# A change to a kernel

A Trainium2 kernel in Tile. Each change is traced through the code before it is run; then its result is given, and at the end why.

## The inputs

From the reference program:

~~~python
D_MODEL = 1024
BATCH = 1
SEQ = 512
DEPTH = 1
HG_WIDTH = D_MODEL // 2
HG_HEAD_DIM = 128
HG_HEADS = HG_WIDTH // HG_HEAD_DIM
ML_WIDTH = D_MODEL - HG_WIDTH
ML_V_DIM = 128
ML_HEADS = ML_WIDTH // ML_V_DIM
ML_QK_DIM = ML_V_DIM // 2
D_MIX = HG_WIDTH + ML_WIDTH
CONV_WIDTH = 4
D_FF = 2816
CHUNK = 64
EPS = 1e-6
SPLIT_SIZES = (HG_WIDTH, HG_WIDTH, HG_WIDTH, HG_WIDTH,
               ML_HEADS * ML_QK_DIM, ML_HEADS * ML_QK_DIM,
               ML_WIDTH, ML_WIDTH,
               ML_HEADS, ML_HEADS)
D_IN = 4 * HG_WIDTH + 2 * ML_HEADS * ML_QK_DIM + 2 * ML_WIDTH + 2 * ML_HEADS
PLE_DIM = 256
FFN_RES_WEIGHT = 0.5
NORM_EPS = 1e-6
Q_BLOCK = 128
MLA_HEADS = 8
MLA_NOPE = 64
MLA_ROPE = 32
MLA_QK = MLA_NOPE + MLA_ROPE
MLA_V = 64
Q_LORA = 384
KV_LORA = 256
ROPE_BASE = 10000.0
SB_HEADS = 8
SB_HEAD_DIM = 64
SB_WIDTH = SB_HEADS * SB_HEAD_DIM
MLA_WIDTH = MLA_HEADS * MLA_V
COL_CQ = Q_LORA
COL_CKV = KV_LORA
COL_KROPE = MLA_ROPE
COL_SB = 3 * SB_WIDTH
def setup_inputs(seed=0):
    out = dict(first_inputs(seed))
    for name, value in second_inputs(seed + 1).items():
        if name != "x":
            out[name + "_2"] = value
    return out
def setup_inputs(seed=0):
    import zlib
    import numpy as np
    out = dict(_drawn_inputs(seed))
    spreads = {}
    factors = {'conv_b': 4.801,
     'ffn1_norm_2': 8.0,
     'mix_norm_2': 8.0,
     'q_latent_norm_2': 8.0,
     'kv_latent_norm_2': 8.0,
     'q_head_norm_2': 8.0,
     'k_head_norm_2': 8.0,
     'ffn2_norm_2': 23.198,
     'ple_norm_2': 64.0,
     'p_2': 2.772,
     'w_ple_gate_2': 4.148,
     'w_ple_proj_2': 2.77}
    for name, (base, spread) in spreads.items():
        noise = np.random.default_rng([zlib.crc32(name.encode()), seed]).standard_normal(out[name].shape)
        drawn = base * np.exp(spread * noise) if base else spread * noise
        out[name] = __import__('jax').numpy.asarray(drawn.astype(out[name].dtype))
    for name, factor in factors.items():
        out[name] = (out[name] * factor).astype(out[name].dtype)
    return out
~~~

## The kernel

This version passes the check below. Parts that the changes do not touch are left out, as marked.

~~~python
import math
from contextlib import ExitStack
import numpy as np
import concourse.bass as bass
import concourse.tile as tile
from concourse import mybir
from concourse._compat import with_exitstack
F32 = mybir.dt.float32
F32R = mybir.dt.float32r
BF16 = mybir.dt.bfloat16
I32 = mybir.dt.int32
AF = mybir.ActivationFunctionType
ALU = mybir.AluOpType
AX = mybir.AxisListType
P = 128
T = 512
NT = T // P
D = 1024
KD = D // P
DFF = 2816
KF = DFF // P
EPS = 1e-6
HALVES = (slice(0, 256), slice(256, 512))
ALL = slice(0, 512)
FIRST = (0, DFF, P, DFF + P)
NM = 4
NF = 6
TWO_PI = 2 * math.pi
TWO_PI_PARTS = (6.28125, 0.0019350051879882812, TWO_PI - 6.28125 - 0.0019350051879882812)
INV_FREQ = np.float32(10000.0) ** (-np.arange(0, 32, 2, dtype=np.float32) / np.float32(32))
# ... lines 31 to 38 left out
def block_kernel(ctx, tc, I, out):
    nc = tc.nc
    PSUM = bass.MemoryType.PSUM
    const = ctx.enter_context(tc.tile_pool(name="const", bufs=1))
    act = ctx.enter_context(tc.tile_pool(name="act", bufs=72))
    wraw = ctx.enter_context(tc.tile_pool(name="wraw", bufs=3))
    whi = ctx.enter_context(tc.tile_pool(name="whi", bufs=4))
    wlo = ctx.enter_context(tc.tile_pool(name="wlo", bufs=4))
    tiny = ctx.enter_context(tc.tile_pool(name="tiny", bufs=2))
    banks = {}
    def psum_pools(**spec):
        if "stack" in banks:
            banks["stack"].close()
        st = banks["stack"] = ExitStack()
        banks["nm"] = spec["m"]
        for tag, n in spec.items():
            banks[tag] = st.enter_context(tc.tile_pool(name="ps" + tag, bufs=n, space=PSUM, reuse_waits="tile"))
    psum_pools(m=NF, x=8 - NF)
    ctx.callback(lambda: banks["stack"].close())
    V, S, G, M = nc.vector, nc.scalar, nc.gpsimd, nc.tensor
    def blocks_(a):
        return a.rearrange("p (c n) -> p c n", n=P)
    group = {"load": None, "ins": [], "name": None}
    after = mybir.DependencyInfo(mybir.DependencyClass.NoSync, mybir.DependencyReason.DATA)
    def table(name):
        ld = S.preload_act_table_set(name).ins
        for i in group["ins"]:
            tc.add_manual_dep(ld, i, after, reason="table")
        group["load"], group["ins"], group["name"] = ld.name, [], name
    def use(name):
        if group["name"] != name:
            table(name)
    def lut(out, in_, func, **kw):
        i = S.activation(out, in_, func, **kw).ins
        tc.add_manual_dep(i, group["load"], after, reason="table")
        group["ins"].append(i.name)
    def in_turn(prev, i):
        if prev is not None:
            tc.add_manual_dep(i.ins, prev, after, reason="turn")
        return i.ins.name
    def A(name, dt=F32, shape=(P, T)):
        return act.tile(list(shape), dt, tag="a", name=name)
    def ps(name):
        return banks["m"].tile([P, T], F32, tag="m", name=name)
    def px(name, tag="x"):
        return banks[tag].tile([P, T], F32, tag=tag, name=name)
    x_in = I["x"].rearrange("a t d -> (a t) d")
    xt = {}
    def load_x(ts, h):
        for t in ts:
            xt[t, h] = A(f"xt{t}{h}")
            nc.sync.dma_start(out=xt[t, h], in_=x_in[t * P:(t + 1) * P, h * T:(h + 1) * T])
    def const_tile(name, shape, dt=F32, value=None):
        t = const.tile(list(shape), dt, name=name)
        if value is not None:
            G.memset(t, value)
        return t
    ident = const_tile("ident", (P, P), value=1.0)
    G.affine_select(out=ident, in_=ident, pattern=[[-1, P]], compare_op=ALU.is_equal, fill=0.0, base=0,
                    channel_multiplier=1)
    ones, eps = const_tile("ones", (P, 1), value=1.0), const_tile("eps", (P, 1), value=EPS)
    rows = {}
    pcols = []
    def load_rows(names, tag, eng):
        prow = A("prow" + tag, F32, (P, P))
        n0 = 0
        for name in names:
            ap = I[name]
            if len(ap.shape) == 3:
                ap = ap.rearrange("a b c -> (a b) c")
            n = ap.shape[0] * ap.shape[1] // P
            eng.dma_start(out=prow[n0:n0 + n, :], in_=ap.rearrange("a (k p) -> (a k) p", p=P))
            rows[name] = (tag, n0)
            n0 += n
        o = px("pcol" + tag)
        M.transpose(o[:, 0:n0], prow[0:n0, :], ident[0:n0, 0:n0])
        pc = const.tile([P, n0], F32, name="pcol" + tag)
        V.tensor_copy(pc, o[:, 0:n0])
        rows[tag] = pc
    def cols(name, k0, n):
        tag, o = rows[name]
        return rows[tag][:, o + k0:o + k0 + n]
    def col(name, i=0, k=0, n=1):
        return cols(name, i * n + k, 1)
# ... lines 123 to 130 left out
    hgain, hg32 = const_tile("hgain", (P, 2)), const_tile("hg32", (P, 2, 32))
    invf, posf = const_tile("invf", (P, 16)), const_tile("posf", (P, NT))
    posi = const_tile("posi", (P, NT), I32)
    rtab = const_tile("rtab", (P, 2, 2, NT, 32))
    lmask = {}
    mpos = mposb.rearrange("p (o n) -> p o n", o=1).to_broadcast([P, NT, P])
    def late_constants():
        load_rows(["norm_post", "ffn1_norm_2", "mix_norm_2", "ffn2_norm_2", "ple_norm_2", "hgrn_norm", "mlstm_norm",
                   "conv_w", "conv_b", "hgrn_lb_logits", "q_latent_norm_2", "kv_latent_norm_2"], "b", nc.gpsimd)
        for i, j in ((0, 0), (1, 2)):
            V.tensor_scalar(gph[:, i * KD:(i + 1) * KD], cols("norm_post", j * KD, KD), 0.5, None, ALU.mult)
        V.tensor_copy(identb, ident)
        ii, jj, xx, gt_ = (A(f"ix{i}", I32, (P, P)) for i in range(4))
        G.iota(ii, pattern=[[0, P]], base=0, channel_multiplier=1)
        G.iota(jj, pattern=[[1, P]], base=0, channel_multiplier=0)
        V.tensor_tensor(xx, ii, jj, ALU.bitwise_xor)
        V.tensor_tensor(gt_, jj, ii, ALU.is_gt)
        for lev in (8, 4, 2, 1, 0):
            mk = const.tile([P, P], I32, name=f"lm{lev}")
            if lev:
                V.scalar_tensor_tensor(mk, xx, 2 * lev, gt_, ALU.is_lt, ALU.mult)
            else:
                V.tensor_tensor(mk, ii, jj, ALU.is_equal)
            lmask[lev] = mk.rearrange("p (o n) -> p o n", o=1).to_broadcast([P, NT, P])
        tmpc = A("tmpc", F32, (P, P))
        V.tensor_tensor(tmpc, jj, ii, ALU.is_gt)
        V.tensor_scalar(nts, tmpc, -1e30, None, ALU.mult)
        V.tensor_scalar(nst, tmpc, 1e30, -1e30, ALU.mult, ALU.add)
        V.tensor_tensor(mposb, ii, jj, ALU.is_gt)
        V.tensor_scalar(mposb, mposb, 1e30, None, ALU.mult)
        V.tensor_tensor(tmpc, ii, jj, ALU.is_ge)
        V.tensor_scalar(ntrir, tmpc, -1.0, None, ALU.mult)
        V.tensor_copy(nonesr, nones)
        V.tensor_copy(identr, ident[:, 0:4])
        G.memset(rst, 1.0)
        G.memset(blocks_(rst)[:, :, 0:1], 0.0)
# ... lines 167 to 170 left out
        for j, name in enumerate(("q_head_norm_2", "k_head_norm_2")):
            nc.gpsimd.dma_start(out=hgain[0:64, j:j + 1], in_=I[name][:, 0:64].rearrange("a p -> p a"))
            nc.gpsimd.dma_start(out=hg32[:, j, :], in_=I[name][:, 64:96].to_broadcast([P, 32]))
        for j in range(16):
            G.memset(invf[:, j:j + 1], float(INV_FREQ[j]))
        nc.gpsimd.dma_start(out=posi, in_=I["positions_2"].rearrange("a (c p) -> p (a c)", p=P))
        V.tensor_copy(posf, posi)
        ang, rn, rni = A("ang", F32, (P, 2, NT, 16)), A("rn", F32, (P, 2, NT, 16)), A("rni", I32, (P, 2, NT, 16))
        for t in range(NT):
            V.tensor_scalar(ang[:, 1, t, :], invf, posf[:, t:t + 1], None, ALU.mult)
# ... lines 181 to 191 left out
        for j in range(2):
            g1, g2 = (hg32[:, j, o:o + 16].rearrange("p (t n) -> p t n", t=1).to_broadcast([P, NT, 16]) for o in (0, 16))
            V.tensor_tensor(rtab[:, j, 0, :, 0:16], ang[:, 0], g1, ALU.mult)
            V.tensor_tensor(rtab[:, j, 0, :, 16:32], ang[:, 0], g2, ALU.mult)
            V.scalar_tensor_tensor(rtab[:, j, 1, :, 0:16], ang[:, 1], -1.0, g2, ALU.mult, ALU.mult)
            V.tensor_tensor(rtab[:, j, 1, :, 16:32], ang[:, 1], g1, ALU.mult)
    def wpiece(src, nk, ncol, name):
        raw = wraw.tile([P, nk, ncol], F32, tag="raw", name=name + "_r", padded_shape=None)
        nc.sync.dma_start(out=raw, in_=src.rearrange("(k p) c -> p k c", p=P))
        hi = whi.tile([P, nk, ncol], F32R, tag="hi", name=name + "_h")
        lo = wlo.tile([P, nk, ncol], F32R, tag="lo", name=name + "_l")
        S.activation(hi, raw, AF.Copy)
        V.tensor_tensor(lo, raw, hi.bitcast(F32), ALU.subtract)
        return [(hi[:, k, :], lo[:, k, :]) for k in range(nk)]
    def wcols(w, nk, c0, name, ncol=P):
        r = []
        for k0 in range(0, nk, KD):
            n = min(KD, nk - k0)
            r += wpiece(w[k0 * P:(k0 + n) * P, c0:c0 + ncol], n, ncol, f"{name}_{k0}")
        return r
    def mm3(o, w, u, first, last):
        M.matmul(o, w[0], u[0], start=first, stop=False)
        M.matmul(o, w[0], u[1], start=False, stop=False)
        issued["last"] = M.matmul(o, w[1], u[0], start=False, stop=last).ins.name
    issued = {}
    def lin_narrow(raw, n, us, R, name):
        ws = whi.tile([P, KD, 2 * n], F32R, tag="hi", name=name + "_h")
# ... lines 219 to 221 left out
        for k in range(KD):
            wide = lambda: M.matmul(o[0:2 * n, :], ws[:, k, :], us[k][0], start=k == 0, stop=k == KD - 1)
            if k == 0:
                wide()
            M.matmul(o[0:n, :], ws[:, k, 0:n], us[k][1], start=False, stop=False)
            if k > 0:
                wide()
        a, b = (A(f"{name}_{i}", shape=(n, T)) for i in range(2))
        V.tensor_tensor(a, o[0:n, :], R[0:n, :], ALU.mult)
        V.tensor_tensor(b, o[n:2 * n, :], R[n:2 * n, :], ALU.mult)
        V.tensor_tensor(a, a, b, ALU.add)
        return a
    def lin(w, c0, us, name):
        if (w.tensor.name, c0) in issued:
            return issued.pop((w.tensor.name, c0))
        n = len(us)
        ws = wcols(w, n, c0, name)
        o = ps(name + "_p")
        for k in range(n):
            mm3(o, ws[k], us[k], k == 0, k == n - 1)
        return o
    def lin_ahead(w, cs, ws, us, name):
        n = len(us)
        os = [ps(f"{name}_{c}_p") for c in cs]
        issued.update({(w.tensor.name, c): o for c, o in zip(cs, os)})
        for sl in HALVES:
            for k in range(n):
                for o, wk in zip(os, ws):
                    mm3(o[:, sl], wk[k], [u[:, sl] for u in us[k]], k == 0, k == n - 1)
                yield
    def split(src, name, g=None, into=None, sl=ALL, turn=None, shape=(P, T)):
        hi, lo = into or (A(name + "_h", F32R, shape), A(name + "_l", F32R, shape))
        h, l = hi[:, sl], lo[:, sl]
        if g is None:
            S.activation(h, src, AF.Copy)
            i = V.tensor_tensor(l, src, h.bitcast(F32), ALU.subtract)
        else:
            S.activation(h, src, AF.Copy, scale=g)
            i = V.scalar_tensor_tensor(l, src, g, h.bitcast(F32), ALU.mult, ALU.subtract)
        if turn is not None:
            turn[0] = in_turn(turn[0], i)
        return hi, lo
    def rsqrt_newton(v, n, name):
        y = tiny.tile([P, n], F32, tag="rs_y", name=name + "_y")
        t = tiny.tile([P, n], F32, tag="rs_t", name=name + "_t")
        yi = y.bitcast(I32)
        V.tensor_scalar(yi, v.bitcast(I32), 1, None, ALU.logical_shift_right)
        V.tensor_scalar(yi, yi, -1.0, float(0x5F3759DF), ALU.mult, ALU.add)
        for _ in range(4):
            V.scalar_tensor_tensor(t, y, -0.5, y, ALU.mult, ALU.mult)
            V.tensor_tensor(t, t, v, ALU.mult)
            V.scalar_tensor_tensor(y, t, 1.5, y, ALU.add, ALU.mult)
        return y
    def colsum(parts, o, blocks=range(NT), behind=None):
        for i, c in enumerate(blocks):
            for j, a in enumerate(parts):
                m = M.matmul(o[:, i:i + 1], a[:, c * P:(c + 1) * P], ones, start=j == 0, stop=j == len(parts) - 1)
                in_turn(behind, m)
    def token_rs(parts, n, name, blocks=range(NT), o=None, behind=None):
        if o is None:
            o = px(name + "_ss")
        nb = len(blocks)
        colsum(parts, o, blocks, behind)
        v, y, t = (tiny.tile([P, nb], F32, tag="rs_" + i, name=f"{name}_{i}") for i in "vyt")
# ... lines 286 to 292 left out
    def spread(r, name, o=None):
        if o is None:
            o = px(name + "_sp")
        for c in range(r.shape[1]):
            M.transpose(o[:, c * P:(c + 1) * P], r[:, c:c + 1].to_broadcast([P, P]), ident)
        return o
    class Squares:
        def __init__(self, n, name):
            self.n, self.name = n, name
            self.parts = [A(name + "_acc"), A(name + "_last")]
        def add(self, src, k, sl=ALL):
            acc, q = self.parts
            if k == 0:
                S.activation(acc[:, sl], src, AF.Square)
            elif k == self.n - 1:
                S.activation(q[:, sl], src, AF.Square)
            else:
                q = A(f"{self.name}_sq{k}_{sl.start}")
                S.activation(q[:, sl], src, AF.Square)
                G.tensor_tensor(acc[:, sl], acc[:, sl], q[:, sl], ALU.add)
    class Normed:
        def __init__(self, g, name):
            self.g, self.name = g, name
            self.us = [(A(f"{name}_u{k}h", F32R), A(f"{name}_u{k}l", F32R)) for k in range(KD)]
            self.sq = Squares(KD, name)
        def chunk(self, x, k, sl=ALL, turn=None):
            split(x[k][:, sl], None, self.g(k), self.us[k], sl, turn)
            self.sq.add(x[k][:, sl], k, sl)
        def factor(self):
            acc, q = self.sq.parts
            V.tensor_tensor(acc, acc, q, ALU.add)
            r = token_rs([acc], D, self.name)
            R = A(self.name + "_R")
            V.tensor_copy(R, spread(r, self.name))
            return self.us, R, r
# ... lines 328 to 341 left out
        def out_half(i):
            for m in last:
                o = ps(f"{name}o{m}{i}_p")[:, 0:256]
                for k in range(n):
                    mm3(o, ws[m][k], [u[:, HALVES[i]] for u in us[k]], k == 0, k == n - 1)
                sq.add(o, m, HALVES[i])
                S.activation(ys[m][:, HALVES[i]], o, AF.Copy, scale=post(m))
        def factor(i):
            r = token_rs(sq.parts, D, f"{name}p{i}", range(2 * i, 2 * i + 2), stats[i][:, 256:])
            spread(r, f"{name}p{i}", stats[i])
# ... lines 352 to 356 left out
        wa = [wcols(w2, KD, c, f"{nx.name}_{c}") for c in cs]
        heads = lin_ahead(w2, cs, wa, nx.us, nx.name)
        turn = [None]
        def put(i):
            turn[0] = in_turn(turn[0], i)
# ... lines 362 to 376 left out
        us, R, _ = nx.factor()
# ... lines 378 to 400 left out
    def lin_tok(w, us, c0, ncol, name, done, group=NT, bank=ps):
# ... lines 402 to 404 left out
        for t0 in range(0, NT, group):
            outs = [bank(f"{name}_{t}")[:, 0:ncol] for t in range(t0, t0 + group)]
            for k0 in range(0, nk, per):
# ... lines 408 to 410 left out
                for j in range(n):
                    k = k0 + j
                    uh, ul = us[k]
                    for t, o in zip(range(t0, t0 + group), outs):
                        b = slice(t * P, (t + 1) * P)
                        M.matmul(o, uh[:, b], ws[k0][j][0], start=k == 0, stop=False)
                        M.matmul(o, ul[:, b], ws[k0][j][0], start=False, stop=False)
# ... lines 418 to 424 left out
    def run(g, n=-1):
        while n:
            n -= 1
            if next(g, g) is g:
                return
    class Fillers:
        def __init__(self, parts):
            self.parts = list(parts)
        def step(self):
            while self.parts:
                if next(self.parts[0][1], self) is not self:
                    return
                self.parts.pop(0)
        def need(self, names):
            while self.parts and (names is None or any(n == p for n in names for p, _ in self.parts)):
                run(self.parts.pop(0)[1])
    def blocks(a, n=P):
        return a.rearrange("p (c n) -> p c n", n=n)
    def causal_av(pd, pa, pb, v, o):
        for c in range(NT):
            M.matmul(o[:, c * P:(c + 1) * P], v[c], pd[:, c * P:(c + 1) * P], start=c == 0, stop=False)
        M.matmul(o[:, P:], v[0], pa[:, 0:3 * P], start=False, stop=False)
        M.matmul(o[:, 2 * P:], v[1], pb[:, 0:2 * P], start=False, stop=False)
        M.matmul(o[:, 3 * P:], v[2], pa[:, 3 * P:], start=False, stop=True)
    def mixer1(x, nx, nxt, ahead):
        w = I["w_mix_in"][0]
        us, R, r = nx.factor()
        lgt = [cols("hgrn_lb_logits", 4 * i, 4) for i in range(2)]
        lt = [const.tile([P, 4], F32, name=f"lbt{i}") for i in range(4)]
# ... lines 454 to 463 left out
        H = 4
        fs, gs, ks, qs, cv, gt, heads, st = ({} for _ in range(8))
        hi_v, mv = [], []
        mix = [None] * 8
        ssq = tiny.tile([P, 8, NT], F32, tag="ssq", name="ssq", bufs=1)
        den = tiny.tile([P, 4, NT], F32, tag="den", name="den", bufs=1)
        def head_in(h, nm):
            c0, to = {"f": (512, fs), "q": (0, qs)}[nm]
            o = lin(w, c0 + h * P, us, f"h{nm}{h}")
            a = to[h] = A(f"{nm}{h}")
            V.tensor_tensor(a, o, R, ALU.mult)
            yield
        def silu(a, name):
            e = A(name + "s")
            lut(e, a, AF.Sigmoid)
            V.tensor_tensor(a, a, e, ALU.mult)
        def gate_in(hs):
            for h in hs:
                f = fs[h]
                lut(f, f, AF.Sigmoid)
                V.tensor_scalar(f, f, omlb[:, h:h + 1], lb[:, h:h + 1], ALU.mult, ALU.add)
                k = ks[h] = A(f"k{h}")
                V.tensor_scalar(k, f, -1.0, 1.0, ALU.mult, ALU.add)
            for h in hs:
                silu(qs[h], f"q{h}")
        def decay(hs):
            for h in hs:
                lut(fs[h], fs[h], AF.Ln)
                g = gs[h] = A(f"G{h}")
                V.tensor_tensor_scan(g, rst, fs[h], 0.0, ALU.mult, ALU.add)
        def conv(i):
            o = lin(w, 2048 + i * P, us, f"mqk{i}")
            c = A(f"cv{i}")
            V.tensor_tensor(c, o, R, ALU.mult)
            y = cv[i] = A(f"cy{i}")
            S.activation(y, c, AF.Identity, scale=col("conv_w", 3, i, 4), bias=col("conv_b", 0, i, 4))
            for j in range(1, 4):
                V.scalar_tensor_tensor(y[:, j:], c[:, :T - j], col("conv_w", 3 - j, i, 4), y[:, j:], ALU.mult, ALU.add)
            yield
        def tok_values(c0, name, vs):
            def done(t, o):
                v = A(f"{name}{t}")
                S.activation(v, o, AF.Copy, scale=r[:, t:t + 1])
                vs.append(v)
            yield from lin_tok(w, us, c0, T, name, done)
        def gates():
            raw = wraw.tile([P, KD, 2, 32], F32, tag="raw", name="gw_r")
# ... lines 511 to 514 left out
            z = lin_narrow(raw.rearrange("p k i c -> p k (i c)"), 64, us, R, "gw")
            li, zf = (A(f"grow{i}", shape=(4, T)) for i in range(2))
            S.activation(li, z[0:4, :], AF.Identity, bias=gbias[0:4, :])
            S.activation(zf, z[32:36, :], AF.Identity, bias=gbias[32:36, :])
            yield
            lf, b, c, mx, em = (A(f"ml{i}", shape=(4, T)) for i in range(5))
            S.activation(lf, zf, AF.Abs)
            lut(lf, lf, AF.Exp, scale=-1.0)
            lut(lf, lf, AF.Ln, bias=1.0)
            V.scalar_tensor_tensor(lf, zf, 0.0, lf, ALU.min, ALU.subtract)
            V.tensor_tensor_scan(b, ones[0:4, :].to_broadcast([4, T]), lf, 0.0, ALU.mult, ALU.add)
            V.tensor_tensor(c, li, b, ALU.subtract)
            V.tensor_tensor_scan(mx, zero[0:4, :].to_broadcast([4, T]), c, 0.0, ALU.add, ALU.max)
            V.tensor_tensor(em, b, mx, ALU.add)
            lut(em, em, AF.Exp, scale=-1.0)
            o = px("gcol")
            for t in range(NT):
                M.transpose(o[:, t * 8:t * 8 + 4], c[:, t * P:(t + 1) * P], ident[0:4, 0:4])
                M.transpose(o[:, t * 8 + 4:t * 8 + 8], em[:, t * P:(t + 1) * P], ident[0:4, 0:4])
            gcol = tiny.tile([P, NT, 8], F32, tag="gcol", name="gcol", bufs=1)
            V.tensor_copy(gcol, o[:, 0:NT * 8].rearrange("p (c n) -> p c n", n=8))
            st["gcol"], st["mx"] = gcol, split(mx, "mx", shape=(4, T))
            yield
        def out_gates(j):
            o = lin(w, (1536 if j < 4 else 3072 - 512) + j * P, us, f"mg{j}")
            gt[j] = A(f"gt{j}")
            V.tensor_tensor(gt[j], o, R, ALU.mult)
            yield
        def hgrn(h):
            g, k, q = gs[h], ks[h], qs[h]
            pd = px(f"pd{h}")
            M.matmul(pd, zerob[:, 0:1].to_broadcast([P, P]), zerob[:, 0:1].to_broadcast([P, T]), start=True, stop=True)
            D = A(f"D{h}")
            lev = 64
            while lev >= 1:
                X = A(f"X{h}_{lev}")
                gv, Xv, kv, qv = (a.rearrange("p (n two b) -> p n two b", two=2, b=lev) for a in (g, X, k, q))
                mid = gv[:, :, 0, lev - 1:lev].to_broadcast([P, T // (2 * lev), lev])
                V.tensor_tensor(Xv[:, :, 0, :], mid, gv[:, :, 0, :], ALU.subtract)
                V.tensor_tensor(Xv[:, :, 1, :], gv[:, :, 1, :], mid, ALU.subtract)
                lut(X, X, AF.Exp)
                V.tensor_tensor(Xv[:, :, 0, :], Xv[:, :, 0, :], kv[:, :, 0, :], ALU.mult)
                V.tensor_tensor(Xv[:, :, 1, :], Xv[:, :, 1, :], qv[:, :, 1, :], ALU.mult)
                if lev >= 16:
                    for n in range(T // (2 * lev)):
                        s0 = n * 2 * lev
                        p0 = s0 % P
                        M.matmul(pd[p0:p0 + lev, s0 + lev:s0 + 2 * lev], X[:, s0:s0 + lev],
                                 X[:, s0 + lev:s0 + 2 * lev], start=True, stop=True)
                    if lev == 16:
                        S.activation(D, pd, AF.Copy)
                else:
                    o = px(f"pl{h}_{lev}")
                    for t in range(NT):
                        b_ = slice(t * P, (t + 1) * P)
                        M.matmul(o[:, b_], X[:, b_], X[:, b_], start=True, stop=True)
                    V.copy_predicated(blocks(D), lmask[lev], blocks(o))
                lev //= 2
                yield
            o = px(f"pl{h}_0")
            for t in range(NT):
                b_ = slice(t * P, (t + 1) * P)
                M.matmul(o[:, b_], k[:, b_], q[:, b_], start=True, stop=True)
            V.copy_predicated(blocks(D), lmask[0], blocks(o))
            yield
            kh, qh = A(f"kh{h}"), A(f"qh{h}")
            end = blocks(g)[:, :, P - 1:P]
            V.tensor_tensor(blocks(kh), end.to_broadcast([P, NT, P]), blocks(g), ALU.subtract)
            lut(kh, kh, AF.Exp)
            V.tensor_tensor(kh, kh, k, ALU.mult)
            lut(qh, g, AF.Exp)
            V.tensor_tensor(qh, qh, q, ALU.mult)
            ge = tiny.tile([P, NT], F32, tag="ge", name=f"ge{h}")
            lut(ge.rearrange("p (c o) -> p c o", o=1), end, AF.Exp)
            qx = A(f"qx{h}")
            V.tensor_scalar(qx[:, 0:P], qh[:, 2 * P:3 * P], ge[:, 1:2], None, ALU.mult)
            V.tensor_scalar(qx[:, 2 * P:3 * P], qh[:, 3 * P:4 * P], ge[:, 2:3], None, ALU.mult)
            V.tensor_scalar(qx[:, P:2 * P], qx[:, 2 * P:3 * P], ge[:, 1:2], None, ALU.mult)
            oa, ob = px(f"oa{h}"), px(f"ob{h}")
            M.matmul(oa[:, 0:P], kh[:, 0:P], qh[:, P:2 * P], start=True, stop=True)
            M.matmul(oa[:, P:3 * P], kh[:, 0:P], qx[:, 0:2 * P], start=True, stop=True)
            M.matmul(oa[:, 3 * P:], kh[:, 2 * P:3 * P], qh[:, 3 * P:], start=True, stop=True)
            M.matmul(ob[:, 0:P], kh[:, P:2 * P], qh[:, 2 * P:3 * P], start=True, stop=True)
            M.matmul(ob[:, P:2 * P], kh[:, P:2 * P], qx[:, 2 * P:3 * P], start=True, stop=True)
            sa, sb = A(f"sa{h}"), A(f"sb{h}", shape=(P, 2 * P))
            S.activation(sa, oa, AF.Copy)
            S.activation(sb, ob[:, 0:2 * P], AF.Copy)
            yield
            need(["hi"])
            o = px(f"ho{h}")
            causal_av(D, sa, sb, [v[:, h * P:(h + 1) * P] for v in hi_v], o)
            yield from finish_head(h, o)
        def finish_head(j, o, ws=None):
# ... lines 608 to 611 left out
            yield
            oc = px(f"hss{j}")
            colsum([sq], oc)
            if ws is not None:
                colsum([ws], oc[:, NT:])
                V.tensor_copy(den[:, j - 4, :], oc[:, NT:2 * NT])
# ... lines 618 to 620 left out
        def hgrn_factor(hs):
            n = len(hs) * NT
            v = tiny.tile([P, n], F32, tag="vv", name=f"vv{hs[0]}")
            V.tensor_scalar(v, ssq[:, hs[0]:hs[0] + len(hs)].rearrange("p h c -> p (h c)"), 1.0 / P, EPS, ALU.mult,
                            ALU.add)
            return rsqrt_newton(v, n, f"hn{hs[0]}")
        def mlstm_factor(hs):
            n = len(hs) * NT
            d = tiny.tile([P, n], F32, tag="md", name=f"md{hs[0]}")
            v = tiny.tile([P, n], F32, tag="mv", name=f"mvv{hs[0]}")
# ... lines 631 to 636 left out
            V.tensor_tensor(v, d, d, ALU.mult)
            V.tensor_tensor(v, v, ssq[:, 4 + hs[0]:4 + hs[0] + len(hs)].rearrange("p h c -> p (h c)"), ALU.mult)
            V.tensor_scalar(v, v, 1.0 / P, EPS, ALU.mult, ALU.add)
            y = rsqrt_newton(v, n, f"mn{hs[0]}")
            V.tensor_tensor(y, y, d, ALU.mult)
            return y
        def gate_head(j, rt):
            sp = spread(rt, f"hsp{j}")
            gn = col("hgrn_norm", 0, j) if j < 4 else col("mlstm_norm", 0, j - 4)
            V.scalar_tensor_tensor(heads[j], heads[j], gn, sp, ALU.mult, ALU.mult)
            V.tensor_tensor(heads[j], heads[j], gt[j], ALU.mult)
            mix[j] = split(heads[j], f"mix{j}")
        def mlstm(h):
            gcol, mx = st["gcol"], st["mx"]
            q = cv[h // 2][64 * (h % 2):64 * (h % 2) + 64, :]
            k = cv[2 + h // 2][64 * (h % 2):64 * (h % 2) + 64, :]
            om = px(f"om{h}")
            for i in range(2):
                M.matmul(om, identr[0:4, h:h + 1].to_broadcast([4, P]), mx[i], start=i == 0, stop=i == 1)
            wd, wa, wb = A(f"wd{h}"), A(f"wa{h}"), A(f"wb{h}", shape=(P, 2 * P))
            V.tensor_tensor(blocks(wd), blocks(om), mpos, ALU.add)
            for t in range(NT):
                lut(wd[:, t * P:(t + 1) * P], wd[:, t * P:(t + 1) * P], AF.Exp, scale=-1.0,
                             bias=gcol[:, t, h:h + 1])
            lut(wa[:, 0:3 * P], om[:, P:], AF.Exp, scale=-1.0, bias=gcol[:, 0, h:h + 1])
            lut(wa[:, 3 * P:], om[:, 3 * P:], AF.Exp, scale=-1.0, bias=gcol[:, 2, h:h + 1])
            lut(wb, om[:, 2 * P:], AF.Exp, scale=-1.0, bias=gcol[:, 1, h:h + 1])
            yield
            od, oa, ob = px(f"sd{h}"), px(f"sa{h}"), px(f"sb{h}")
            for t in range(NT):
                b_ = slice(t * P, (t + 1) * P)
                M.matmul(od[:, b_], k[:, b_], q[:, b_], start=True, stop=True)
            M.matmul(oa[:, 0:3 * P], k[:, 0:P], q[:, P:], start=True, stop=True)
            M.matmul(oa[:, 3 * P:], k[:, 2 * P:3 * P], q[:, 3 * P:], start=True, stop=True)
            M.matmul(ob[:, 0:2 * P], k[:, P:2 * P], q[:, 2 * P:], start=True, stop=True)
            V.scalar_tensor_tensor(wd, od, 0.125, wd, ALU.mult, ALU.mult)
            V.scalar_tensor_tensor(wa, oa, 0.125, wa, ALU.mult, ALU.mult)
            V.scalar_tensor_tensor(wb, ob[:, 0:2 * P], 0.125, wb, ALU.mult, ALU.mult)
            ws = A(f"ws{h}")
            G.tensor_copy(ws[:, 0:P], wd[:, 0:P])
            G.tensor_tensor(ws[:, P:], wd[:, P:], wa[:, 0:3 * P], ALU.add)
            G.tensor_tensor(ws[:, 2 * P:], ws[:, 2 * P:], wb, ALU.add)
            G.tensor_tensor(ws[:, 3 * P:], ws[:, 3 * P:], wa[:, 3 * P:], ALU.add)
            yield
            need(["mv"])
            o = px(f"mo{h}")
            causal_av(wd, wa, wb, [v[:, h * P:(h + 1) * P] for v in mv], o)
            yield from finish_head(4 + h, o, ws)
        def sigma(hs):
            need([f"{c}{h}" for h in hs for c in "fq"])
            use(SIG)
            gate_in(hs)
            use(EXP)
            decay(hs)
        def conv_silu(i):
            need([f"cv{i}"])
            use(SIG)
            silu(cv[i], f"cv{i}")
        def gate_sigma(js):
            need([f"og{j}" for j in js])
            use(SIG)
            for j in js:
                if j < 4:
                    silu(gt[j], f"gt{j}")
                else:
                    lut(gt[j], gt[j], AF.Sigmoid)
        def gated(js):
            for j in js:
                while j not in ended:
                    head(j)
            rt = hgrn_factor(js) if js[0] < 4 else mlstm_factor([j - 4 for j in js])
            for i, j in enumerate(js):
                gate_head(j, rt[:, i * NT:(i + 1) * NT])
        parts = {f"{c}{h}": head_in(h, c) for h in range(4) for c in "fq"}
        parts.update({f"cv{i}": conv(i) for i in range(4)})
        parts.update({f"og{j}": out_gates(j) for j in range(8)})
        parts.update(hi=tok_values(1024, "hi", hi_v), mv=tok_values(2560, "mv", mv), gates=gates())
        L = Fillers([(n, parts[n]) for n in ORDER1.split()])
        need = L.need
        SIG, EXP = "sigmoid_and_others", "natural_log_exp_and_others"
        done, ended = set(), set()
        def once(name, f):
            if name not in done:
                done.add(name)
                f()
        gens = {}
        def head(c):
            if c not in gens:
                gens[c] = hgrn(c) if c < 4 else mlstm(c - 4)
                if c < 4:
                    once(f"d{c}", lambda: sigma([c]))
                else:
                    for i in (0, 1, 2, 3):
                        once(f"c{i}", lambda: conv_silu(i))
                    need(["gates"])
                use(EXP)
            run(gens[c], 1)
        need(["q2"])
        psum_pools(m=NM, x=8 - NM)
        for c in STEPS1:
            if c == ".":
                L.step()
            elif c.isdigit():
                head(int(c))
            elif c in "abcd":
                once("d" + "0123"["abcd".index(c)], lambda: sigma(["abcd".index(c)]))
            elif c in "efgh":
                i = "efgh".index(c)
                once(f"c{i}", lambda: conv_silu(i))
            elif c in "ABCDEFGH":
                j = "ABCDEFGH".index(c)
                once(f"s{j}", lambda: gate_sigma([j]))
            elif c in "wxyz":
                j = 2 * "wxyz".index(c)
                for k in (j, j + 1):
                    once(f"s{k}", lambda: gate_sigma([k]))
                gated((j, j + 1))
            elif c == "P":
                once("P", lambda: psum_pools(m=NF, x=8 - NF))
        L.need(None)
        assert all(m is not None for m in mix)
        once("P", lambda: psum_pools(m=NF, x=8 - NF))
        table("sqrt_and_others")
        return out_post(x, I["w_mix_out"][0], mix, lambda k: col("norm_post", 1, k, KD), 3, nxt, ahead, "m1")
    def mixer2(x, nx, nxt):
        psum_pools(m=NM, x=8 - NM)
        w = I["w_in_2"][0]
        us, R, r = nx.factor()
        sqk, sv, osb, pair, mpair, gate = {}, [], [None] * 4, {}, {}, {}
        bc = lambda a, n: a.rearrange("p (t o) -> p t o", o=1).to_broadcast([P, NT, n])
        def sb_qk(j):
            o = lin(w, 672 + j * P, us, f"sb{j}")
            a = A(f"sqk{j}")
            lo, up = slice(0, 64), slice(64, P)
            s0, s1 = (A(f"sqk{j}{i}", F32R) for i in range(2))
            if j < 4:
# ... lines 773 to 787 left out
        def sb_v():
            def done(t, o):
                a = A(f"sv{t}")
                S.activation(a, o, AF.Copy, scale=r[:, t:t + 1])
                sv.append(a)
            yield from lin_tok(w, us, 672 + 1024, T, "sv", done)
        def gate_in(i, m):
            o = lin(w, 2208 + i * D + m * P, us, f"gt{i}{m}")
            gate[i, m] = A(f"gate{i}{m}")
            V.tensor_tensor(gate[i, m], o, R, ALU.mult)
            yield
        def gate_sigma(i):
            Y.need([f"g{i}{m}" for m in range(KD)])
            use(SIG)
            for m in range(KD):
                lut(gate[i, m], gate[i, m], AF.Sigmoid)
        def sb(h):
            q, k, ql = sqk[h // 2][h % 2], sqk[4 + h // 2][h % 2], sqk[h // 2][2][h % 2]
            width = (4 * P, 3 * P, 3 * P)
            def parts(a):
                return [a[0], a[1], a[2][:, P:], a[2][:, 0:P]]
            zb = [px(f"z{i}{h}") for i in range(3)]
            for c, z in ((0, zb[0]), (2, zb[2][:, 2 * P:]), (3, zb[2][:, 0:2 * P]), (1, zb[1][:, 0:3 * P])):
                t0, b = min(c, 2) * P, slice(c * P, (c + 1) * P)
# ... lines 812 to 824 left out
            def exact(l, name, into=None):
                hi, lo = into or (A(f"{name}{j}{h}", F32R, (P, l.shape[1])) for j in "hl")
                S.activation(hi, l, AF.Copy)
                V.tensor_tensor(lo, l, hi.bitcast(F32), ALU.subtract)
                return hi, lo
# ... lines 830 to 853 left out
            yield
        def av_pair(o, v, ps_, g):
            for c in range(NT):
                for i in (g, g + 1):
                    M.matmul(o[64 * (i - g):64 * (i - g) + 64, c * P:], v(c, i), ps_[i][c], start=c == 0,
                             stop=c == NT - 1)
        lat = {}
        def latent(c0, n, gname, name):
# ... lines 862 to 871 left out
            r2, v = (tiny.tile([P, NT], F32, tag=f"{name}t{i}", name=f"{name}t{i}", bufs=1) for i in range(2))
# ... lines 873 to 876 left out
            tl = tiny.tile([P, NT], F32, tag=name + "tl", name=name + "tl", bufs=1)
# ... lines 878 to 880 left out
        kr, krr, ksq = (tiny.tile([P, NT, 32], F32, tag=f"kr{i}", name=f"kr{i}", bufs=1) for i in range(3))
        krs = tiny.tile([P, NT], F32, tag="krs", name="krs", bufs=1)
        def rope(src, j, t, nh, name):
            a, b = (tiny.tile([P, nh, 32], F32, tag=f"rp{i}", name=f"{name}{i}") for i in range(2))
            tc_ = rtab[:, j, 0, t].rearrange("p (o n) -> p o n", o=1)
            ts_ = rtab[:, j, 1, t].rearrange("p (o n) -> p o n", o=1)
            V.tensor_tensor(a, src, tc_.to_broadcast([P, nh, 32]), ALU.mult)
            V.tensor_tensor(b[:, :, 0:16], src[:, :, 16:32], ts_[:, :, 0:16].to_broadcast([P, nh, 16]), ALU.mult)
            V.tensor_tensor(b[:, :, 16:32], src[:, :, 0:16], ts_[:, :, 16:32].to_broadcast([P, nh, 16]), ALU.mult)
            return a, b
        def key_rope():
            raw = wraw.tile([P, KD, 32], F32, tag="raw", name="kr_r")
# ... lines 893 to 905 left out
        ssk = tiny.tile([P, 2, NT, 8], F32, tag="ssk", name="ssk", bufs=1)
        qt, kt, vt = {}, {}, []
        def q_up(c):
            def done(t, o):
                a, sq = A(f"qt{c}{t}", shape=(P, 384)), A(f"qsq{c}{t}", shape=(P, 384))
                S.activation(a, o, AF.Copy)
                S.activation(sq, o, AF.Square)
                V.tensor_reduce(ssk[:, 0, t, 4 * c:4 * c + 4], sq.rearrange("p (h d) -> p h d", d=96), AX.X, ALU.add)
                qv = a.rearrange("p (h d) -> p h d", d=96)
                a_, b_ = rope(qv[:, :, 64:96], 0, t, 4, f"qro{c}{t}")
                V.tensor_tensor(qv[:, :, 64:96], a_, b_, ALU.add)
                qt[c, t] = a
            yield from lin_tok(I["w_q_up_2"][0], lat["cq"][0], c * 384, 384, f"qup{c}", done, 2)
        def kv_up(c):
            ckv, tkv = lat["ckv"]
            def done(t, o):
                a, sq = A(f"kt{c}{t}", shape=(P, 384)), A(f"ksq{c}{t}", shape=(P, 256))
                if c == 0:
                    vt.append(A(f"vt{t}"))
                ov = o.rearrange("p (h d) -> p h d", d=128)
                S.activation(a.rearrange("p (h d) -> p h d", d=96)[:, :, 0:64], ov[:, :, 0:64], AF.Copy)
                S.activation(sq.rearrange("p (h d) -> p h d", d=64), ov[:, :, 0:64], AF.Square)
                S.activation(vt[t][:, c * 256:(c + 1) * 256].rearrange("p (h d) -> p h d", d=64), ov[:, :, 64:128],
                             AF.Copy, scale=tkv[:, t:t + 1])
                V.tensor_reduce(ssk[:, 1, t, 4 * c:4 * c + 4], sq.rearrange("p (h d) -> p h d", d=64), AX.X, ALU.add)
                kt[c, t] = a
            yield from lin_tok(I["w_kv_up_2"][0], ckv, c * T, T, f"kvup{c}", done, 2)
        sc, tk = (tiny.tile([P, NT, 8], F32, tag=f"sck{i}", name=f"sck{i}", bufs=1) for i in range(2))
        qT, kT, msum, omla = {}, {}, {}, [None] * 4
        def head_factor(i, tl):
            hs = tiny.tile([P, NT, 8], F32, tag=f"hs{i}", name=f"hs{i}", bufs=1)
            t2 = tiny.tile([P, NT], F32, tag=f"ht{i}", name=f"ht{i}", bufs=1)
            V.tensor_tensor(t2, tl, tl, ALU.mult)
            V.tensor_tensor(hs, ssk[:, i], bc(t2, 8), ALU.mult)
            if i == 1:
                V.tensor_tensor(hs, hs, bc(krs, 8), ALU.add)
            hsf = hs.rearrange("p t h -> p (t h)")
            V.tensor_scalar(hsf, hsf, 1.0 / 96, EPS, ALU.mult, ALU.add)
            return rsqrt_newton(hsf, 32, f"hr{i}").rearrange("p (t h) -> p t h", h=8)
        def q_scales():
            tq = lat["cq"][1]
            V.tensor_tensor(sc, head_factor(0, tq), bc(tq, 8), ALU.mult)
            V.tensor_scalar(sc, sc, 96.0 ** -0.5, None, ALU.mult)
# ... lines 949 to 961 left out
        def mla(h):
# ... lines 963 to 970 left out
            if h % 2 == 0:
                msum[h // 2] = tiny.tile([P, NT, 2], F32, tag="sums", name=f"sums{h}")
            sums = msum[h // 2][:, :, h % 2]
            es = [None] * NT
            for i, ts in enumerate(((3,), (2, 0), (1,))):
# ... lines 976 to 983 left out
                for t in ts:
                    o, e = es[t]
                    mx = tiny.tile([P, 2], F32, tag="mx", name=f"mx{h}{t}", bufs=4)
# ... lines 987 to 1005 left out
            if h ^ 1 in mpair:
# ... lines 1007 to 1009 left out
                rc = tiny.tile([P, NT, 2], F32, tag="rc", name=f"rc{h}")
# ... lines 1011 to 1020 left out
            yield
        def branch(i, m, wb, u):
            o = lin(wb, m * P, u, f"br{i}{m}")
            V.tensor_tensor(gate[i, m], gate[i, m], o, ALU.mult)
        def sb_branch(m):
            once("s", lambda: gate_sigma(1))
            for h in range(8):
                run(heads[h])
            branch(1, m, I["w_branch_sb_2"][0], osb)
            yield
        SIG, LN, EXP = "sigmoid_and_others", "natural_log_exp_and_others", "exp_and_others"
        parts = {f"qk{j}": sb_qk(j) for j in range(8)}
        parts.update(sv=sb_v(), cq=latent(0, 3, "q_latent_norm_2", "cq"), ckv=latent(384, 2, "kv_latent_norm_2", "ckv"),
                     kr=key_rope(), qu0=q_up(0), qu1=q_up(1), ku0=kv_up(0), ku1=kv_up(1))
        parts.update({f"g{i}{m}": gate_in(i, m) for i in range(2) for m in range(KD)})
        parts.update({f"b{m}": sb_branch(m) for m in range(KD)})
        X, Y = (Fillers([(n, parts[n]) for n in o.split()]) for o in (ORDER2X, ORDER2Y))
        done = set()
        def once(name, f):
            if name not in done:
                done.add(name)
                f()
        def q_ready():
            X.need(["qu0", "qu1"])
            q_scales()
        def k_ready():
            X.need(["ku0", "ku1", "kr"])
            k_scales()
        def mla_banks():
            X.need(None)
            for h in range(8):
                run(heads[h])
            psum_pools(m=2, s=3, t=2, o=1)
# ... lines 1054 to 1105 left out
            def project(t, o):
                proj.append(A(f"pj{c}{t}"))
                V.tensor_copy(proj[t], o)
            def gated(t, o):
                a = A(f"sg{c}{t}")
                lut(a, o, AF.Sigmoid, scale=rs[0][:, t:t + 1])
                o = px(f"xo{c}{t}")
                for k in range(4):
                    M.transpose(o[:, k * P:(k + 1) * P], x[4 * c + k][:, t * P:(t + 1) * P], ident)
                V.tensor_tensor(a, a, proj[t], ALU.mult)
                V.tensor_tensor(a, a, o, ALU.add)
                nc.sync.dma_start(out=out[t * P:(t + 1) * P, c * T:(c + 1) * T], in_=a)
# ... lines 1118 to 1162 left out
_INS = ['x', 'norm_pre', 'norm_post', 'ffn1_w_in', 'ffn1_w_out', 'w_mix_in', 'conv_w', 'conv_b', 'mlstm_gate_bias',
# ... lines 1164 to 1167 left out
_OUTS = [((1, 512, 1024), 'float32')]
def build(shapes):
# ... lines 1170 to 1174 left out
    for name in _INS:
        shape, dtype = shapes[name]
        args[name] = nc.dram_tensor(f"in_{name}_dram", shape, _mybir.dt.from_np(dtype), kind="ExternalInput").ap()
    out = nc.dram_tensor("out_0_dram", _OUTS[0][0], _mybir.dt.float32, kind="ExternalOutput").ap()
# ... lines 1179 to 1181 left out
def kernel(**inputs):
    import numpy as _np
    from concourse.bass_utils import run_bass_kernel_spmd as _run
    arrays = {name: _np.ascontiguousarray(inputs[name]) for name in _INS}
    nc = build({name: (a.shape, a.dtype) for name, a in arrays.items()})
    r = _run(nc, [{f"in_{name}_dram": a for name, a in arrays.items()}], core_ids=[0])
    return r.results[0]["out_0_dram"]
~~~

## The check

Each version is built for the chip and then run in the instruction-level simulator with its race detector on. The run must end, and the outputs must be finite and agree with the reference within bounds. A version can fail by a data race, a semaphore race, a deadlock, NaN or inf, wrong values, a read of memory that it has not written, or a refusal by the build. The simulator fills memory that was never written with NaN and refuses most reads of bytes that still belong to an earlier tile. Tile gives a tile its slot at its first write; tiles of one tag take their slots in the order in which the code first writes them, while other ready work may be reordered; a deadlock over slots is found when the kernel is built.

## Change 1, to the kernel above

~~~diff
--- before.py
+++ after.py
@@ -140,18 +140,21 @@
         for i, j in ((0, 0), (1, 2)):
             V.tensor_scalar(gph[:, i * KD:(i + 1) * KD], cols("norm_post", j * KD, KD), 0.5, None, ALU.mult)
         V.tensor_copy(identb, ident)
-        ii, jj, xx, gt_ = (A(f"ix{i}", I32, (P, P)) for i in range(4))
+        ii, jj = (A(f"ix{i}", I32, (P, P)) for i in range(2))
+        im, xx, gt_ = (A(f"im{i}", I32, (P, 32)) for i in range(3))
         G.iota(ii, pattern=[[0, P]], base=0, channel_multiplier=1)
         G.iota(jj, pattern=[[1, P]], base=0, channel_multiplier=0)
-        V.tensor_tensor(xx, ii, jj, ALU.bitwise_xor)
-        V.tensor_tensor(gt_, jj, ii, ALU.is_gt)
-        for lev in (8, 4, 2, 1, 0):
-            mk = const.tile([P, P], I32, name=f"lm{lev}")
+        for p0 in range(0, P, 32):
+            G.iota(im[p0:p0 + 32, :], pattern=[[0, 32]], base=0, channel_multiplier=1)
+        V.tensor_tensor(xx, im, jj[:, 0:32], ALU.bitwise_xor)
+        V.tensor_tensor(gt_, jj[:, 0:32], im, ALU.is_gt)
+        for lev in (16, 8, 4, 2, 1, 0):
+            mk = const.tile([P, 32], I32, name=f"lm{lev}")
             if lev:
                 V.scalar_tensor_tensor(mk, xx, 2 * lev, gt_, ALU.is_lt, ALU.mult)
             else:
-                V.tensor_tensor(mk, ii, jj, ALU.is_equal)
-            lmask[lev] = mk.rearrange("p (o n) -> p o n", o=1).to_broadcast([P, NT, P])
+                V.tensor_tensor(mk, im, jj[:, 0:32], ALU.is_equal)
+            lmask[lev] = mk.rearrange("p (o n) -> p o n", o=1).to_broadcast([P, NT, 32])
         tmpc = A("tmpc", F32, (P, P))
         V.tensor_tensor(tmpc, jj, ii, ALU.is_gt)
         V.tensor_scalar(nts, tmpc, -1e30, None, ALU.mult)
@@ -540,11 +543,18 @@
             gt[j] = A(f"gt{j}")
             V.tensor_tensor(gt[j], o, R, ALU.mult)
             yield
+        def diagonal(h, lev, a, b, D):
+            o = px(f"pl{h}_{lev}")[:, 0:P]
+            for n in range(T // 32):
+                t, p0, b_ = 32 * n // P, 32 * n % P, slice(32 * n, 32 * n + 32)
+                M.matmul(o[p0:p0 + 32, 32 * t:32 * t + 32], a[:, b_], b[:, b_], start=True, stop=True)
+            V.copy_predicated(blocks(D, 32), lmask[lev], blocks(o, 32))
         def hgrn(h):
             g, k, q = gs[h], ks[h], qs[h]
             pd = px(f"pd{h}")
             M.matmul(pd, zerob[:, 0:1].to_broadcast([P, P]), zerob[:, 0:1].to_broadcast([P, T]), start=True, stop=True)
-            D = A(f"D{h}")
+            D, D32 = A(f"D{h}"), A(f"D32{h}", shape=(P, P))
+            G.memset(D32, 0.0)
             lev = 64
             while lev >= 1:
                 X = A(f"X{h}_{lev}")
@@ -555,27 +565,21 @@
                 lut(X, X, AF.Exp)
                 V.tensor_tensor(Xv[:, :, 0, :], Xv[:, :, 0, :], kv[:, :, 0, :], ALU.mult)
                 V.tensor_tensor(Xv[:, :, 1, :], Xv[:, :, 1, :], qv[:, :, 1, :], ALU.mult)
-                if lev >= 16:
+                if lev >= 32:
                     for n in range(T // (2 * lev)):
                         s0 = n * 2 * lev
                         p0 = s0 % P
                         M.matmul(pd[p0:p0 + lev, s0 + lev:s0 + 2 * lev], X[:, s0:s0 + lev],
                                  X[:, s0 + lev:s0 + 2 * lev], start=True, stop=True)
-                    if lev == 16:
+                    if lev == 32:
                         S.activation(D, pd, AF.Copy)
                 else:
-                    o = px(f"pl{h}_{lev}")
-                    for t in range(NT):
-                        b_ = slice(t * P, (t + 1) * P)
-                        M.matmul(o[:, b_], X[:, b_], X[:, b_], start=True, stop=True)
-                    V.copy_predicated(blocks(D), lmask[lev], blocks(o))
+                    diagonal(h, lev, X, X, D32)
                 lev //= 2
                 yield
-            o = px(f"pl{h}_0")
-            for t in range(NT):
-                b_ = slice(t * P, (t + 1) * P)
-                M.matmul(o[:, b_], k[:, b_], q[:, b_], start=True, stop=True)
-            V.copy_predicated(blocks(D), lmask[0], blocks(o))
+            diagonal(h, 0, k, q, D32)
+            for p0 in range(0, P, 32):
+                G.tensor_copy(blocks(D)[p0:p0 + 32, :, p0:p0 + 32], blocks(D32, 32)[p0:p0 + 32])
             yield
             kh, qh = A(f"kh{h}"), A(f"qh{h}")
             end = blocks(g)[:, :, P - 1:P]
~~~

### Trace

1. The diff, in order.
   - `late_constants`: `ii, jj` stay `[128,128]`. `im, xx, gt_` become `[128,32]` I32 tiles of tag "a". Four iotas fill `im`. The masks `lm16` to `lm0` become `[128,32]` const tiles, and `lmask` views become `[128,4,32]`.
   - New `diagonal`: one "x" PSUM tile, columns 0:128, sixteen matmuls, and a predicated copy into `D32`.
   - `hgrn` start: a new tile `D32` `[128,128]` F32 of tag "a", with a GpSimd memset.
   - `hgrn` levels: `pd` takes levels 64 and 32 only, and `D` is copied at level 32. Levels 16 to 0 go through `diagonal`. Four GpSimd copies then move `D32` into `D`.

2. Mask construction. `G.iota(im[p0:p0 + 32, :], pattern=[[0, 32]], base=0, channel_multiplier=1)` runs for p0 = 0, 32, 64, 96 and writes all 128 rows. Does the channel count restart at the operand's first partition? If it does, row 37 holds 5 and `im` is p mod 32. If it were absolute, row 37 would hold 37, and `gt_` would fail for every column. The Trainium skill does not state iota's channel origin. The page on VectorE state says its flops go by channel counted from the instruction's start partition, but that is another engine. The four separate calls with base 0 only make sense with a relative count. A small doubt stays.

3. Mask values with `im` = p mod 32. At level 16, `xx < 32` always holds, so the mask is the strict upper triangle of the 32-block. At level 8, `xx < 16` keeps pairs in the same 16-block with j > i. At level 1, `xx < 2` keeps (even, even+1). Level 0 is equality with `jj[:, 0:32]`. The loop `(16, 8, 4, 2, 1, 0)` supplies every key `diagonal` asks for. `tmpc` and the later masks still read full-width `ii` and `jj`, both written by iota. Their former readers `xx` and `gt_` are not used at width 128 afterwards in the printed lines.

4. Matmuls in `diagonal`. n = 0: t = 0, p0 = 0, columns 0:32, operands 0:32. n = 5: t = 160 // 128 = 1, p0 = 32, `b_` = 160:192, output `o[32:64, 32:64]`. n = 15: t = 3, p0 = 96, `b_` = 480:512, output `o[96:128, 96:128]`. The stationary operand is `[128,32]`, so M = 32 and the output is 32 by 32. Starts 0, 32, 64 and 96 are the column-tile positions the tensor page allows. The contraction is all 128 partitions, so there is only one row tile.

5. Does a later `start=True` damage an earlier block? For p0 = 0, the matmuls at n = 0, 4, 8, 12 write columns 0:32, 32:64, 64:96 and 96:128 of one bank and quadrant. Each clears the bits of that region. The PSUM page says only bits are cleared and bytes keep their data, readable by VectorE. No block accumulates afterwards, so the cleared bits have no later use. The sixteen outputs cover 4 quadrants by 4 column groups, which is all of `o[:, 0:P]`; no unwritten PSUM column is read.

6. The predicated copy. `blocks(D32, 32)`, `lmask[lev]` and `blocks(o, 32)` are all `[128,4,32]`. The outer `blocks(a, n=P)` accepts 32. VectorE has one PSUM tensor input, and its SBUF operands start at partition 0, so no quadrant difference appears. `D32` keeps its old value where the mask is 0; does that read unwritten memory? `G.memset(D32, 0.0)` writes all 128 columns first, and Tile orders the engines through tile accesses.

7. Values by level. At level 64, `pd` gets rows 0:64 and columns 64:128 of each 128-block. At level 32, n = 0 to 7: n = 0 writes rows 0:32, columns 32:64; n = 1 has s0 = 64, p0 = 64 and writes rows 64:96, columns 96:128; n = 7 has s0 = 448, p0 = 64, columns 480:512. Together these are all strict-upper 32-block pairs: (0,1), (2,3), and (0 or 1 with 2 or 3). The initial zero matmul covers the rest of `pd`. `S.activation(D, pd, AF.Copy)` follows level 32, after the last matmul into `pd`.

8. Do junk products survive in `D32`? At level 16, entries with both indices in one half hold k·k or q·q products. Level 8 overwrites those inside each 16-block, and so on down; level 1 leaves only the pair (even, odd), and level 0 writes the diagonal. Below the diagonal no mask is set, so the memset zero remains. For entry (row 3, column 20) the xor is 23, so only level 16 writes it, with first half k and second half q, the right product. The previous levels covered the same triangle.

9. Final move. For p0 = 32, `blocks(D)[32:64, :, 32:64]` receives `blocks(D32, 32)[32:64]`: shapes `[32,4,32]` both. Row p, group t lands at column 128t + 32 + c, exactly the block built from operands 128t+32. For p0 = 96 the columns are 96:128 of each block. Both sides are SBUF, so GpSimd never touches PSUM. Tile supplies the waits on the VectorE writes and on the ScalarE write of `D`. `causal_av(D, ...)` reads after these copies.

10. Slots. `D32` occupies one more "a" slot of 72 per active head, from the first yield to the final move. Its first write comes before `X{h}_64`; `D` is now written after `X{h}_32`, one level earlier than before. Could in-order allocation block? `D32`'s release needs its own head's X tiles and PSUM tiles, written later. A rough live count at mid-mixer: `x` 8, `us` 16, `R` 1, values 8, q/k/g 12, `cv` 4, `gt` 8, `mx` 2, about 59, plus roughly seven for a head. One more fits, though `STEPS1` is left out and several open heads add one each. PSUM use keeps one "x" tile per level, as before. The first hunk briefly takes five index tiles in place of four, released once the masks are made.

11. Space. Tag "a" slots remain 2 KiB since `D32` is 512 bytes. Const masks shrink from 5 × 512 to 6 × 128 bytes. No growth exists.

12. Weighing. No certain fault was found. The remaining doubts are the iota origin, which would give wrong values, and slot pressure, which would be a deadlock at build. The riskiest new access is the predicated copy into `D32`, closed by `G.memset(D32, 0.0)` together with full coverage of `o` by sixteen matmuls. The forecast is a pass.

Verdict before the run: it passes the check (chance of passing: 80 in 100).

### Result

The version passed the check. It also gave the right result on a Trainium2 chip.

## Why change 1 passed

A near version read memory that it had not written, or went out of bounds:

~~~text
RuntimeError: Attempt to read data for psum tensor pl0_8_3580 (id: 90) accessed memory that's potentially conflicting with
  - f1_sp_530 (line 84, id: 23)
  - f1p0_2748 (line 84, id: 72)
  - m1_ss_3261 (line 84, id: 80)
~~~

From that version to this one (the hunks that bear on the fault; 4 others are left out):

~~~diff
--- before.py
+++ after.py
@@ -141,16 +141,19 @@
             V.tensor_scalar(gph[:, i * KD:(i + 1) * KD], cols("norm_post", j * KD, KD), 0.5, None, ALU.mult)
         V.tensor_copy(identb, ident)
-        ii, jj, xx, gt_ = (A(f"ix{i}", I32, (P, P)) for i in range(4))
+        ii, jj = (A(f"ix{i}", I32, (P, P)) for i in range(2))
+        im, xx, gt_ = (A(f"im{i}", I32, (P, 32)) for i in range(3))
         G.iota(ii, pattern=[[0, P]], base=0, channel_multiplier=1)
         G.iota(jj, pattern=[[1, P]], base=0, channel_multiplier=0)
-        V.tensor_tensor(xx, ii, jj, ALU.bitwise_xor)
-        V.tensor_tensor(gt_, jj, ii, ALU.is_gt)
-        for lev in (8, 4, 2, 1, 0):
-            mk = const.tile([P, P], I32, name=f"lm{lev}")
+        for p0 in range(0, P, 32):
+            G.iota(im[p0:p0 + 32, :], pattern=[[0, 32]], base=0, channel_multiplier=1)
+        V.tensor_tensor(xx, im, jj[:, 0:32], ALU.bitwise_xor)
+        V.tensor_tensor(gt_, jj[:, 0:32], im, ALU.is_gt)
+        for lev in (16, 8, 4, 2, 1, 0):
+            mk = const.tile([P, 32], I32, name=f"lm{lev}")
             if lev:
                 V.scalar_tensor_tensor(mk, xx, 2 * lev, gt_, ALU.is_lt, ALU.mult)
             else:
-                V.tensor_tensor(mk, ii, jj, ALU.is_equal)
-            lmask[lev] = mk.rearrange("p (o n) -> p o n", o=1).to_broadcast([P, NT, P])
+                V.tensor_tensor(mk, im, jj[:, 0:32], ALU.is_equal)
+            lmask[lev] = mk.rearrange("p (o n) -> p o n", o=1).to_broadcast([P, NT, 32])
         tmpc = A("tmpc", F32, (P, P))
         V.tensor_tensor(tmpc, jj, ii, ALU.is_gt)
@@ -541,13 +544,16 @@
             V.tensor_tensor(gt[j], o, R, ALU.mult)
             yield
-        def diagonal(o, a, b):
+        def diagonal(h, lev, a, b, D):
+            o = px(f"pl{h}_{lev}")[:, 0:P]
             for n in range(T // 32):
-                p0, b_ = 32 * n % P, slice(32 * n, 32 * n + 32)
-                M.matmul(o[p0:p0 + 32, b_], a[:, b_], b[:, b_], start=True, stop=True)
+                t, p0, b_ = 32 * n // P, 32 * n % P, slice(32 * n, 32 * n + 32)
+                M.matmul(o[p0:p0 + 32, 32 * t:32 * t + 32], a[:, b_], b[:, b_], start=True, stop=True)
+            V.copy_predicated(blocks(D, 32), lmask[lev], blocks(o, 32))
         def hgrn(h):
             g, k, q = gs[h], ks[h], qs[h]
             pd = px(f"pd{h}")
             M.matmul(pd, zerob[:, 0:1].to_broadcast([P, P]), zerob[:, 0:1].to_broadcast([P, T]), start=True, stop=True)
-            D = A(f"D{h}")
+            D, D32 = A(f"D{h}"), A(f"D32{h}", shape=(P, P))
+            G.memset(D32, 0.0)
             lev = 64
             while lev >= 1:
@@ -566,15 +572,13 @@
                         M.matmul(pd[p0:p0 + lev, s0 + lev:s0 + 2 * lev], X[:, s0:s0 + lev],
                                  X[:, s0 + lev:s0 + 2 * lev], start=True, stop=True)
-                    if lev == 16:
+                    if lev == 32:
                         S.activation(D, pd, AF.Copy)
                 else:
-                    o = px(f"pl{h}_{lev}")
-                    diagonal(o, X, X)
-                    V.copy_predicated(blocks(D), lmask[lev], blocks(o))
+                    diagonal(h, lev, X, X, D32)
                 lev //= 2
                 yield
-            o = px(f"pl{h}_0")
-            diagonal(o, k, q)
-            V.copy_predicated(blocks(D), lmask[0], blocks(o))
+            diagonal(h, 0, k, q, D32)
+            for p0 in range(0, P, 32):
+                G.tensor_copy(blocks(D)[p0:p0 + 32, :, p0:p0 + 32], blocks(D32, 32)[p0:p0 + 32])
             yield
             kh, qh = A(f"kh{h}"), A(f"qh{h}")
~~~

The place most likely to break is the predicated copy, because VectorE reads the whole source region, whatever the mask later selects.

In the near version `o` was the full `[128,512]` tile, and `M.matmul(o[p0:p0 + 32, b_], ...)` wrote only sixteen 32-by-32 blocks: 16,384 of 65,536 elements. `V.copy_predicated(blocks(D), lmask[lev], blocks(o))` then read all of them. The message names `pl0_8_3580`, head 0 at level 8, the first level that version sent through `diagonal`, and lists earlier tiles whose bytes still lay there. The message does not name the instruction, but this copy is the only one in the printed lines that reads that tile.

The changed code takes `px(...)[:, 0:P]` and writes `o[p0:p0 + 32, 32 * t:32 * t + 32]`. With t = n // 4 and p0 = 32(n mod 4), the sixteen outputs fill all 16,384 elements exactly, and `blocks(o, 32)` reads only those. In the original kernel four 128-by-128 matmuls covered the tile.

The deciding rule is the check's: it refuses most reads of bytes that still belong to an earlier tile, a predicated copy's source among them. The near version's masks select only pairs inside written blocks, so chip harm there looks unlikely (not run).

On the target side, `G.memset(D32, 0.0)` supplies the entries that no mask writes. Later `start=True` matmuls clear bits, not data, by the PSUM page.

The trace in hindsight. Step 5 decided it: sixteen outputs cover all of `o[:, 0:P]`, so "no unwritten PSUM column is read"; step 6 adds the memset.

Step 10 is false in "PSUM use keeps one "x" tile per level, as before". Level 16 formerly wrote into `pd` and took no tile of its own; the `pl` tiles per head go from five to six. Step 10 also has `D32` held "from the first yield"; its memset precedes the first yield.

Step 10's slot judgement rested on the left-out `STEPS1` and a rough count. Step 2 left the iota origin open. The result settles both: the build found no slot deadlock, and the values were right in the simulator and on the chip.

To carry over. When matmuls are cut down to diagonal blocks, compare the union of their PSUM outputs with the whole region the following predicated copy reads, since the mask does not exempt unselected elements from the check.
